# Transformer layer with convolution, block attention, memory attention and an MLP

A Trainium2 kernel in Tile, and a series of changes to it. Each change is traced through the code, then its result is given.

The kernel runs its large projections as seven-product block multiplications: each product `g` has 28 steps, four per entry of `order`, and every fp32 operand is split into a high and a low part for `pe`. `put` and `after` place jobs at steps: `ahead` runs the splits and sums of a step before its matmul, in the order in which they were put, and `behind` and `later` run loads, norms and stores after it. Weights, activations and operands live in 20 `pg` pages, with smaller `w4` and `s2` tiles and eight PSUM banks. `act` makes the high parts, `dve` and `pool` the low parts and sums, and `sp` issues the loads and stores. The code order fixes which value each job reads; the waits between engines are generated from the tracked accesses of each tile.

## The inputs

The reference program's inputs, by name, type and shape:

~~~text
x: float32 [1, 2048, 1024]
mem: float32 [1, 256, 1024]
g_mix: float32 [1024]
w_in: float32 [1024, 3072]
conv_w: float32 [3, 512]
g_attn_out: float32 [512]
g_conv_out: float32 [512]
w_out: float32 [1024, 1024]
g_xattn: float32 [1024]
g_mem: float32 [1024]
w_q_mem: float32 [1024, 1024]
w_kv_mem: float32 [1024, 2048]
w_o_mem: float32 [1024, 1024]
g_mlp: float32 [1024]
w_up: float32 [1024, 4096]
w_down: float32 [4096, 1024]
g_final: float32 [1024]
~~~

## The kernel

This version passes the check below. Parts that the changes do not touch are left out, as marked.

~~~python
import concourse.bass as bass
from concourse import mybir
F32 = mybir.dt.float32
F32R = mybir.dt.float32r
AF = mybir.ActivationFunctionType
OP = mybir.AluOpType
AX = mybir.AxisListType
PSUM = bass.MemoryType.PSUM
T, D, FF, J = 2048, 1024, 4096, 256
KC = D // 128
NTB = T // 512
HT = 1024
EPS = 1e-6
NEG = -1e30
NPAGE, NW, NS = 20, 6, 10
def f(ap):
    return ap.bitcast(F32)
class Later:
    def __init__(self):
        self.t, self.n, self.todo = 0, 0, []
    def at(self, d, fn, *args):
        self.todo.append((self.t + d, self.n, fn, args))
        self.n += 1
    def tick(self):
        self.t += 1
        due = sorted(x for x in self.todo if x[0] <= self.t)
        self.todo = [x for x in self.todo if x[0] > self.t]
        for _, _, fn, args in due:
            fn(*args)
    def flush(self):
        while self.todo:
            self.tick()
def body(tc, a, out):
    with tc.manual_schedule():
        _body(tc, a, out)
def _body(tc, a, out):
    nc = tc.nc
    pe, dve, act, pool, sp = nc.tensor, nc.vector, nc.scalar, nc.gpsimd, nc.sync
    cp = tc.alloc_tile_pool(name="const", bufs=1)
    dp = tc.alloc_tile_pool(name="dram", bufs=1, space=bass.MemoryType.DRAM)
    mp = tc.alloc_tile_pool(name="main", bufs=1)
    pp = tc.alloc_tile_pool(name="psum", bufs=1, space=PSUM)
    lt = Later()
    later, tick = lt.at, lt.tick
    def page(shape, dt=F32):
        return mp.tile(shape, dt, name="pg", tag="pg", bufs=NPAGE)
    def w4(shape, dt=F32):
        return mp.tile(shape, dt, name="w4", tag="w4", bufs=NW)
    def s2(shape, dt=F32):
        return mp.tile(shape, dt, name="s2", tag="s2", bufs=NS)
    def bank(shape=(128, 512)):
        return pp.tile(list(shape), F32, name="ps", tag="ps", bufs=8)
    def const(name, shape):
        t = cp.tile(shape, F32, name=name)
        sp.dma_start(t, a[name])
        return t
    vd = dp.tile([3, T, 512], F32, name="vd")
    qkd = dp.tile([4, 4, 128, T], F32, name="qkd")
    bgd = dp.tile([NTB, 128, 4, 512], F32, name="bgd")
    ud = dp.tile([2, 128, 4, 512], F32, name="ud")
    cvd = dp.tile([4, 128, T], F32, name="cvd")
    atd = dp.tile([4, 128, T], F32, name="atd")
    x1d = dp.tile([KC, 128, T], F32, name="x1d")
    aqd = dp.tile([2, 2, 128, 4, 512], F32, name="aqd")
    wbd = dp.tile([2, 2, 128, 4, 512], F32, name="wbd")
    ptd = dp.tile([2, 2, 2, 128, 4, 512], F32, name="ptd")
    x2d = dp.tile([KC, 128, T], F32, name="x2d")
    memd = dp.tile([128, KC, J], F32, name="memd")
    mzd = dp.tile([4, 2, 3, 2, T], F32, name="mzd")
    btd = dp.tile([4, 3, 2, T], F32, name="btd")
    def split(hi, lo, src, eng=None):
        act.activation(hi, src, AF.Copy)
        (eng or dve).tensor_tensor(lo, src, f(hi), OP.subtract)
    def mm3(ps, items):
        n = len(items)
        for i, (wh, wl, xh, xl) in enumerate(items):
            pe.matmul(ps, wh, xh, start=i == 0, stop=False)
            pe.matmul(ps, wh, xl, start=False, stop=False)
            pe.matmul(ps, wl, xh, start=False, stop=i == n - 1)
    def rsqrt(dst, src, n, width):
        tmp = cp.tile([128, 32], F32, name="tmp", bufs=2)
# ... lines 82 to 89 left out
    def rows(acc):
        st = bank()
        n = acc.shape[1] // 128
        for j in range(n):
            pe.matmul(st[:, j:j + 1], acc[:, j * 128:j * 128 + 128], ones, start=True, stop=True)
        return st[:, :n]
    def bcast(r):
        rb = bank()
        n = r.shape[1]
        for j in range(n):
            pe.transpose(rb[:, j * 128:j * 128 + 128], r[:, j:j + 1].to_broadcast([128, 128]), ident)
        return rb[:, :n * 128]
    def rvec():
        return cp.tile([128, 8], F32, name="rvec", bufs=4)
    def addsq(acc, c, eng=None):
        if acc is None:
            acc = s2([128, c.shape[1]])
            act.activation(acc, c, AF.Square)
            return acc
        sq = s2([128, c.shape[1]])
        act.activation(sq, c, AF.Square)
        (eng or pool).tensor_tensor(acc, acc, sq, OP.add)
        return acc
    class Weights:
        def __init__(self, srcs, deep):
            self.srcs, self.deep, self.raw, self.hl = srcs, deep, {}, {}
        def load(self, i):
            if i >= len(self.srcs) or i in self.raw:
                return
            i -= i % 2
            t = page([128, 2, KC, 128])
            for j in range(2):
                self.raw[i + j] = t[:, j]
                sp.dma_start(t[:, j], self.srcs[i + j].rearrange("p (k c) -> p k c", k=KC))
        def split(self, i):
            if i < len(self.srcs) and i not in self.hl:
                self.load(i)
                self.hl[i] = w4([128, KC, 128], F32R), w4([128, KC, 128], F32R)
                for j, e in enumerate((dve if i else pool, pool)):
                    split(*(t_[:, 4 * j:4 * j + 4] for t_ in (*self.hl[i], self.raw[i])), e)
        def get(self, i):
            for d in range(2 + self.deep):
                self.split(i + d)
            for d in range(2, 5):
                self.load(i + d)
            return self.hl[i]
    order = (1, 2, 6, 7, 4, 5, 3)
    QUAD = [(0, 0), (0, 1), (1, 0), (1, 1)]
    DST = {1: (0, 0), 2: (0, 0), 6: (0, 1), 7: (1, 1), 4: (1, 0), 5: (1, 1), 3: (0, 1)}
    DONE = (2, 4, 5, 3)
    KIND = dict(enumerate(["vg", "ux", "qk"] * 2 + [None] * 2 + ["w", "w", "s", "s", "o", "o"] + ["up", "down"] * 8, -2))
    NS_ = len(KIND) - 2
    KEEP = {g: kd in ("ux", "qk", "up") or g == 1 for g, kd in KIND.items()}
    BQ = {g: {} for g in KIND}
    WQ, WP, OP_, S2_, TS, C = {}, {}, {}, {}, {}, {}
    LOOK = 4
    bk, pss, OUT = {}, {}, {}
    WSUM = ({3: (-2, -1, 4, 5), 2: (-2, -1, 4, 5), 1: (14, 15, 16, 17), 4: (18, 19, 20, 21)},
            {3: (-2, -1, 2, 4), 2: (-2, 0, 3, 5), 1: (10, 13, 14, 17), 4: (18, 19, 20, 21)})
    OSUM = ({3: (0, 1, 2, 3), 2: (0, 1, 2, 3), 4: (6, 7, 8, 9), 1: (10, 11, 12, 13)},
            {3: (7, 7, 8, 8), 4: (11, 11, 12, 12), 1: (15, 15, 16, 16)})
    def w_load(g, i, j):
        WQ[g, i, j] = t_ = page([128, 4, 512])
        kd = KIND[g]
        if kd == "s":
            for m in range(4):
                t0 = g % 2 * HT + i * 512 + m * 128
                sp.dma_start(t_[:, m].rearrange("p (k c) -> p k c", k=4),
                             x1d[4 * j:4 * j + 4, :, t0:t0 + 128].rearrange("k p c -> p k c"))
        elif kd == "o":
            sp.dma_start(t_, wbd[i, j])
        else:
            src, r = {"vg": ("w_in", 0), "ux": ("w_in", 8), "qk": ("w_in", 16), "w": ("w_out", 0)}.get(kd, ("w_" + kd, (g - 12) // 2 % 4 * 8))
            if kd == "w":
                j = 1 - j
            sp.dma_start(t_, a[src][r + 4 * i:r + 4 * i + 4, :, j * 512:j * 512 + 512].rearrange("m p c -> p m c"))
    def w_hi(n):
        g, r = divmod(n, 28)
        p, m = order[r // 4], r % 4
        src = S2_[m] if p in (6, 3) else WQ[g, *{1: (0, 0), 2: (0, 1), 7: (0, 0), 4: (1, 1), 5: (1, 0)}[p]][:, m]
        if KIND[g] == "vg" and m > 1:
            WP[n] = t_ = page([128, 2, 4, 256], F32R) if m == 2 else WP[n - 1]
            hi, lo = (t_[:, l, :, m % 2 * 128:m % 2 * 128 + 128] for l in range(2))
            src = src.rearrange("p (k c) -> p k c", k=4)
        else:
            WP[n] = t_ = w4([128, 2, 4, 128], F32R)
            hi, lo = (t_[:, l].rearrange("p k c -> p (k c)") for l in range(2))
        act.activation(hi, src, AF.Copy)
        WP["lo", n] = lo, src, hi
    def w_lo(n, eng):
        lo, src, hi = WP.pop(("lo", n))
        eng.tensor_tensor(lo, src, f(hi), OP.subtract)
    def w_sum(g, i, m):
        a11, a12, a21, a22 = (WQ[g, i_, j][:, m] for i_, j in QUAD)
        eng = pool if g == 6 and m > 1 else dve
        if i == 3:
            eng.tensor_tensor(a11, a11, a21, OP.subtract)
        if i == 2:
            S2_[m] = s2([128, 512])
            eng.tensor_tensor(S2_[m], a22, a11, OP.subtract)
        if i == 1:
            dve.tensor_tensor(a21, a21, a22, OP.add)
        if i == 4:
            dve.tensor_tensor(S2_[m], a12, S2_[m], OP.subtract)
    def o_sum(g, i, k):
        b11, b12, b21, b22 = (BQ[g][q][:, k] for q in QUAD)
        if g == -2:
            x, kx, y, op, to = {3: (b22, 4, b12, OP.subtract, b12), 2: (b11, 0, b12, OP.add, b11),
                                4: (b21, 4, b11, OP.subtract, b21), 1: (b22, 4, b11, OP.subtract, b11)}[i]
            dve.scalar_tensor_tensor(to, x, g_mix[:, kx + k:kx + k + 1], y, op0=OP.mult, op1=op)
            return
        if KEEP[g]:
            x, y, op = {3: (b12, b11, OP.subtract), 4: (b21, b12, OP.subtract), 1: (b22, b12, OP.subtract)}[i]
            to = TS[g, i, k] = s2([128, 512])
        else:
            x, y, op, to = {3: (b22, b12, OP.subtract, b12), 2: (b11, b12, OP.add, b11),
                            4: (b21, b11, OP.subtract, b21), 1: (b22, b11, OP.subtract, b11)}[i]
        dve.tensor_tensor(to, x, y, op)
    def o_hi(o, k):
        g, r = divmod(o, 7)
        p = order[r]
        if k == 0:
            OP_[o] = [page([128, 4, 512], F32R) for l in range(2)]
        if KEEP[g] and p in (7, 4, 5):
            src = TS[g, {7: 3, 4: 4, 5: 1}[p], k]
        else:
            q = ({1: (0, 0), 2: (1, 0), 6: (0, 1), 3: (1, 1)} if KEEP[g] else
                 {1: (0, 0), 2: (1, 0), 6: (0, 0), 7: (0, 1), 4: (1, 0), 5: (0, 0), 3: (1, 1)})[p]
            src = BQ[g][q][:, k]
        hi, lo = (OP_[o][l][:, k] for l in range(2))
        gk = {1: k, 2: 4 + k, 3: 4 + k}.get(p) if g == -2 else None
        if gk is None:
            act.activation(hi, src, AF.Copy)
        else:
            act.activation(hi, src, AF.Copy, scale=g_mix[:, gk:gk + 1])
        OP_["lo", o, k] = lo, src, hi, gk
    def o_lo(o, k, eng):
        lo, src, hi, gk = OP_.pop(("lo", o, k))
        if gk is None:
            eng.tensor_tensor(lo, src, f(hi), OP.subtract)
        else:
            eng.scalar_tensor_tensor(lo, src, g_mix[:, gk:gk + 1], f(hi), op0=OP.mult, op1=OP.subtract)
    plan, post = {}, {}
    def put(n, *job):
        plan.setdefault(n, []).append(job)
    def after(n, *job):
        post.setdefault(n, []).append(job)
    def w_eng(n):
        g = n // 28
        return dve if n % 4 == 1 and (KIND[g] in ("ux", "up", "down") and g != 19 or g == 10) else pool
    steps = [n for n in range(-56, NS_ * 28) if KIND[n // 28]]
    W0, V0 = 6 * 28, -56
    def w_at(n):
        if W0 <= n < W0 + 4:
            return W0 + (-2, -1, 0, 0)[n - W0], W0 + (-1, 0, 0, 1)[n - W0]
        if V0 + 8 <= n < V0 + 12:
            return (V0 + 7 + (n - V0 - 8) // 2,) * 2
        return n - LOOK, n - LOOK + 1
    def o_at(n, k):
        if n == V0:
            return n - 4, n - 4
        if n == V0 + 8:
            return (V0 + 6 + k // 2,) * 2
        return n - 4 + k // 2, n - 3 + k // 2
    for n in steps:
        put(w_at(n)[0], w_hi, n)
        if n % 4 == 0:
            for k in range(4):
                put(o_at(n, k)[0], o_hi, n // 4, k)
    put(V0 + 4, lambda: x_half())
    for n in steps:
        put(w_at(n)[1], w_lo, n, w_eng(n))
        if n % 4 == 0:
            for k in range(4):
                put(o_at(n, k)[1], o_lo, n // 4, k, dve)
    for g in KIND:
        if KIND[g]:
            for fn, tab in ((w_sum, WSUM[KEEP[g]]), (o_sum, OSUM[KEEP[g]])):
                for i, ds in tab.items():
                    for m, d in enumerate(ds):
                        if g == 6 and i in (2, 3):
                            d = (1, 2, 4, 5)[m] if fn is w_sum else (3, 3, 4, 4)[m]
                        if g == -2 and i in (2, 3):
                            d = (6 if fn is w_sum else 5) + m // 2
                        if g == -2 and fn is o_sum and i == 4:
                            d = 8 + m
                        put(28 * g + d, fn, g, i, m)
        if KIND[g] and g + 1 < NS_ and KIND[g + 1]:
            for d, q in ((13, (0, 0)), (19, (1, 1)), (21, (1, 0)), (22, (0, 1))):
                after(28 * g + d, w_load, g + 1, *q)
    def ahead(n):
        for fn, *args in plan.pop(n, ()):
            fn(*args)
    def behind(n):
        for fn, *args in post.pop(n, ()):
            fn(*args)
    def done(n):
        g, r = divmod(n, 28)
        OUT[KIND[g]](g, order[r // 4], r % 4, pss.pop(n))
    def step(n, prev=True):
        if prev:
            done(n - 1)
        ahead(n)
        pss[n] = mlp_mm(n)
        behind(n)
        tick()
# ... lines 296 to 318 left out
    def half(hf, j):
        return slice(hf * HT + j * 512, hf * HT + j * 512 + 512)
    acc_ = {}
    def square(key, y, eng):
        sq = s2([128, 512])
        act.activation(sq, y, AF.Square)
        if key not in acc_:
            acc_[key] = sq
        else:
            later(1, eng.tensor_tensor, acc_[key], acc_[key], sq, OP.add)
    def dma(dst, src):
        sp.dma_start(dst, src)
    XH = [{}, {}]
    BQ.update({-1: XH[0], 0: XH[0], 1: XH[1], 2: XH[1], 3: XH[1]})
    XR, rx, rbx = BQ[-2], {}, {}
    def h_load(to, hf, i, j):
        to[i, j] = page([128, 4, 512])
        sp.dma_start(to[i, j], a["xT"][:, 4 * i:4 * i + 4, half(hf, j)])
    WQ[-2, 0, 0] = page([128, 4, 512])
    XR[0, 0] = page([128, 4, 512])
    g_mix = cp.tile([128, KC], F32, name="g_mix")
    sp.dma_start(WQ[-2, 0, 0][:, 0], a["w_in"][0, :, :512])
    for k in range(4):
        sp.dma_start(XR[0, 0][:, k], a["xT"][:, k, :512])
        if k == 0:
            sp.dma_start(g_mix, a["g_mix"])
    for m in range(1, 4):
        sp.dma_start(WQ[-2, 0, 0][:, m], a["w_in"][m, :, :512])
    ones = cp.tile([128, 1], F32, name="ones")
    dve.memset(ones, 1.0)
    dummy = cp.tile([128, 1], F32, name="dummy")
    act.activation(dummy, ones, AF.Sqrt)
    WQ[-2, 0, 1] = page([128, 4, 512])
    sp.dma_start(WQ[-2, 0, 1][:, 0], a["w_in"][0, :, 512:])
    h_load(XR, 0, 1, 0)
    for m in range(1, 4):
        sp.dma_start(WQ[-2, 0, 1][:, m], a["w_in"][m, :, 512:])
    h_load(XR, 0, 0, 1)
    h_load(XR, 0, 1, 1)
    w_load(-2, 1, 0)
    WQ[-2, 1, 1] = page([128, 4, 512])
    for m in range(4):
        sp.dma_start(WQ[-2, 1, 1][:, m], a["w_in"][4 + m, :, 512:])
    ident = const("ident", [128, 128])
    g_ac = const("g_ac", [128, KC])
    g_x = const("g_xattn", [128, KC])
    g_mem = const("g_mem", [128, KC])
    g_mlp = const("g_mlp", [128, KC])
    g_fin = const("g_final", [128, KC])
    cw = const("conv_w", [128, 4, 3])
    r1 = cp.tile([128, 16], F32, name="r1")
    r1s = cp.tile([128, 16], F32, name="r1s")
    ss2 = cp.tile([128, 16], F32, name="ss2")
    rc = cp.tile([128, 16], F32, name="rc")
    X01 = XR[0, 1]
    def x_half():
        XR[0, 1] = page([128, 4, 512])
        for k in range(4):
            act.activation(XR[0, 1][:, k], X01[:, k], AF.Copy, scale=g_mix[:, k:k + 1])
    def h_sq(hf, i, j, k):
        x = XH[1][i, j] if hf else X01 if (i, j) == (0, 1) else XR[i, j]
        square(("x", hf, j), x[:, k], pool)
    def h_rows(hf, j):
        st = rows(acc_["x", hf, j])
        rx[hf, j] = rvec()
        rsqrt(rx[hf, j][:, :4], st, 4, D)
    def h_rb(hf, j):
        rbx[hf, j] = s2([128, 512])
        act.activation(rbx[hf, j], bcast(rx[hf, j][:, :4]), AF.Copy)
    def h_scale(hf, i, j, k):
        x = XH[hf][i, j][:, k]
        dve.scalar_tensor_tensor(x, x, g_mix[:, 4 * i + k:4 * i + k + 1], rbx[hf, j], op0=OP.mult, op1=OP.mult)
    def h_sum(hf, k):
        b11, b12, b21, b22 = (XH[hf][q][:, k] for q in QUAD)
        dve.tensor_tensor(b12, b22, b12, OP.subtract)
        dve.tensor_tensor(b12, b11, b12, OP.add)
    def store_v(b, i, vs):
        a_, rr = divmod(b, 4)
        cs = slice(i * 256, i * 256 + 256)
        sp.dma_start(vd[2, b * 128:b * 128 + 128, cs], vs)
        sp.dma_start(vd[1].rearrange("(n rr a u) c -> rr a n u c", n=4, rr=4, a=4)[rr, a_][:, :, cs], vs)
        sp.dma_start(vd[0].rearrange("(n r u) c -> r n u c", n=16, r=16)[b][:, :, cs], vs)
# ... lines 401 to 411 left out
    def vg_done(g, i, j, m):
# ... lines 413 to 415 left out
            if hf == 0:
                dve.tensor_tensor(c[:, m], c[:, m], rbx[0, j], OP.mult)
            if m == 1:
                later(1, dma, bgd[2 * hf + j, :, 2 * i:2 * i + 2], c[:, 0:2])
            return
        for t in range(2):
            b = 2 * m - 4 + t
            vs = c[:, m, t * 256:t * 256 + 256]
            if hf == 0:
                act.activation(vs, vs, AF.Copy, scale=rx[0, j][:, b:b + 1])
            later(1, store_v, hf * 8 + j * 4 + b, i, vs)
    for i, j, ds in ((0, 0, (2, 2, 3, 3)), (1, 0, (6, 6, 7, 7)), (1, 1, (8, 8, 9, 9)), (0, 1, (10, 10, 11, 11))):
        for k in range(4):
            after(V0 + ds[k], h_sq, 0, i, j, k)
    for d, fn, j in ((10, h_rows, 0), (11, h_rb, 0), (13, h_rows, 1), (14, h_rb, 1)):
        after(V0 + d, fn, 0, j)
    for hf, n, q in ((0, V0, {(0, 0): 12, (1, 0): 16, (1, 1): 19, (0, 1): 21}),
                     (1, 0, {(0, 0): 5, (1, 0): 7, (1, 1): 15, (0, 1): 17})):
        for (i, j), d in q.items():
            after(n + d, h_load, XH[hf], hf, i, j)
        for i, j, ds in ((0, 0, (17, 18, 19, 20)), (1, 0, (21, 22, 23, 24)), (1, 1, (26, 26, 27, 27)), (0, 1, (28, 28, 29, 30))):
            for k in range(4):
                after(n + ds[k], h_scale, hf, i, j, k)
        for k in range(4):
            after(n + 29 + k, h_sum, hf, k)
    for i, j, d in ((0, 0, 8), (1, 0, 10), (1, 1, 18), (0, 1, 20)):
        for k in range(4):
            after(d + k // 2, h_sq, 1, i, j, k)
    for d, fn, j in ((15, h_rows, 0), (16, h_rb, 0), (24, h_rows, 1), (25, h_rb, 1)):
        after(d, fn, 1, j)
    U, BG, CY = {}, {}, {}
    def ux_out(g, p, m, ps):
        hf = (g + 1) // 3
        i, j = DST[p]
        if i == 0 or j:
            if (g, i, j) not in C:
                C[g, i, j] = page([128, 4, 512])
            c = C[g, i, j][:, m]
        if p in (1, 6, 7):
            act.activation(c, ps, AF.Copy)
        elif p == 4:
            c = C[g, 0, 0][:, m]
            dve.tensor_tensor(c, ps, c, OP.mult)
        else:
            dve.tensor_tensor(c, ps, c, OP.add)
            if p == 3:
                dve.tensor_tensor(c, c, C[g, 1, 1][:, m], OP.mult)
        if p in (4, 3) and m == 3:
            U[hf, j] = C[g, 0, j]
            if hf == 0:
                later(1, dma, ud[j], U[hf, j])
    def qk_split(g, i, j, m, src):
# ... lines 468 to 470 left out
        act.activation(t_[:, 0], src, AF.Copy)
        later(1, dve.tensor_tensor, t_[:, 1], src, f(t_[:, 0]), OP.subtract)
        for l in range(2):
            later(1 + l, dma, qkd[m, 2 * i + l, :, half(g // 3, j)], f(t_[:, l]))
# ... lines 475 to 488 left out
    def u_load(j):
        U[0, j] = page([128, 4, 512])
        sp.dma_start(U[0, j], ud[j])
    def bg_load(hf, j):
        BG[hf, j] = page([128, 4, 512])
        sp.dma_start(BG[hf, j], bgd[2 * hf + j])
# ... lines 495 to 502 left out
    def conv(hf, j, c):
# ... lines 504 to 509 left out
        for i in (1, 0):
            later(2 - i, conv_tap, y, u, before[:, before.shape[1] - 256 + 128 * i:], cw[:, c, i:i + 1])
        later(2, (pool if hf == j else dve).tensor_tensor, y, y, BG[hf, j][:, c], OP.mult)
        later(3, square, ("c", tb), y, pool)
        if c == 3:
            later(3, dma, cvd[:, :, half(hf, j)].rearrange("c p t -> p c t"), CY[tb])
            later(6, conv_rows, tb)
    def conv_tap(y, u, before, w):
        n = before.shape[1]
        dve.scalar_tensor_tensor(y[:, n:], u[:, :512 - n], w, y[:, n:], op0=OP.mult, op1=OP.add)
        dve.scalar_tensor_tensor(y[:, :n], before, w, y[:, :n], op0=OP.mult, op1=OP.add)
    def conv_rows(tb):
        rsqrt(rc[:, tb * 4:tb * 4 + 4], rows(acc_["c", tb]), 4, 512)
    for n, fn, *args in ((57, u_load, 0), (57, u_load, 1), (58, bg_load, 0, 1), (80, bg_load, 1, 0), (95, bg_load, 1, 1),
                         (111, u_edge), (106, u_load, 0), (108, bg_load, 0, 0)):
        after(n, fn, *args)
    for (hf, j), ds in {(0, 1): (60, 63, 66, 70), (1, 0): (85, 88, 91, 94), (1, 1): (103, 105, 107, 109),
                        (0, 0): (117, 118, 119, 121)}.items():
        for c in range(4):
            after(ds[c], conv, hf, j, c)
    mem = {}
    def mem_load(src):
        mem["x"] = page([128, KC, J])
        sp.dma_start(mem["x"], src)
    def mk(k):
        return mem["x"][:, k]
    def mem_sum(k):
        mem["acc"] = addsq(mem.get("acc"), mk(k), dve)
    def mem_rows():
        st = rows(mem["acc"])
        mem["r"] = rvec()
        rsqrt(mem["r"][:, :2], st, 2, D)
    def mem_scale(k):
        if k == 0:
            mem["rb"] = bcast(mem["r"][:, :2])
        dve.scalar_tensor_tensor(mk(k), mk(k), g_mem[:, k:k + 1], mem["rb"], op0=OP.mult, op1=OP.mult)
        if k == 7:
            later(2, dma, memd, mem["x"])
    def mem_pages():
        mem["hl"] = [page([128, KC, J], F32R) for l in range(2)]
    def mem_split(k):
        split(mem["hl"][0][:, k], mem["hl"][1][:, k], mk(k), pool)
    WS2 = Weights([a["w_kv"][i] for i in range(8)] + [a["w_qT"][i] for i in range(8)], True)
    for n, fn, *args in ((32, mem_load, a["memT"]), (40, mem_rows), (94, mem_load, memd), (98, mem_pages),
                         (98, WS2.load, 0), (106, WS2.load, 2), (109, WS2.load, 4), (108, WS2.split, 0), (110, WS2.split, 1)):
        after(n, fn, *args)
    for k in range(KC):
        after(34 + k // 2, mem_sum, k)
        after(41 + k // 1, mem_scale, k)
        after(103 + k // 2, mem_split, k)
    for n in range(V0 - 4, V0):
        ahead(n)
    for n in range(V0, 4 * 28):
        step(n, n > V0)
    done(4 * 28 - 1)
    K, QT, VT = {}, {}, {}
    def load_q(pr):
        for h in range(2):
            QT[pr, 2, h] = t_ = page([128, T], F32R)
            for l in range(2):
                sp.dma_start(f(t_[l * 64:l * 64 + 64]), qkd[pr, l, h * 64:h * 64 + 64])
    def order_q(pr, pat, b):
        h, b = divmod(b, 4)
        if b == 0:
            QT[pr, pat, h] = page([128, T], F32R)
        src, to = f(QT[pr, 2, h])[:, b * 512:b * 512 + 512], QT[pr, pat, h]
        if pat:
            to = to.rearrange("p (n rr a u) -> p a rr n u", n=4, rr=4, a=4)[:, b]
            pool.tensor_copy(to, src.rearrange("p (rr n u) -> p rr n u", rr=4, n=4))
        else:
            to = to.rearrange("p (n b r u) -> p b r n u", n=16, b=4, r=4)[:, b]
            src = src.rearrange("p (r n u) -> p r n u", r=4, n=16)
            if b % 2:
                act.activation(to, src, AF.Copy)
            else:
                dve.tensor_copy(to, src)
    def load_k(pr, h, i):
        K[pr, h, i] = t_ = page([128, T], F32R)
        src = qkd[pr, 2 + i, h * 64:h * 64 + 64]
        sp.dma_start(f(t_[0:64]), src)
        if pr:
            sp.dma_start(f(t_[64:128]), src)
    def dup_k(h, i):
        dve.tensor_copy(K[0, h, i][64:128], f(K[0, h, i][0:64]))
    def load_v(pr, pat):
        VT[pr, pat] = t_ = page([128, 16, 128])
        sp.dma_start(t_, vd[pat].rearrange("(b q) c -> q b c", q=128)[:, :, pr * 128:pr * 128 + 128])
# ... lines 597 to 601 left out
    QO = (0, 2, 4, 6, 8, 9, 11, 13)
    def halves(t_, pat):
        if pat == 1:
            return t_.rearrange("p (a h u) -> p h a u", a=4, h=2)
        return t_.rearrange("p (r h u) -> p h r u", r=16, h=2)
    def first(pat, b):
        return pat == 2 or (pat == 1 and b < 4) or (pat == 0 and b == 0)
    def qk(i):
        pr, pat, b = units[i]
        if pat == 2 and b == 0:
            stat[pr] = cp.tile([128, 2, 96], F32, name="stat", bufs=2)
# ... lines 613 to 620 left out
        kj = {(1, 10): 0, (1, 13): 1, (0, 1): 2, (0, 4): 3}.get((pat, b))
        if kj is not None and pr < 3:
            load_k(pr + 1, kj // 2, kj % 2)
        S = bank()
        Sm = s2([128, 512])
        P = s2([128, 512])
# ... lines 627 to 667 left out
    def kblocks(i):
        pr, pat, b = units[i]
        if first(pat, b):
            return [(0, b)]
        return [(0, b - 4 if pat == 1 else b - 1), (1, b)]
# ... lines 673 to 683 left out
    def pv(i):
# ... lines 685 to 691 left out
        V = VT[pr, pat]
# ... lines 693 to 708 left out
    def comb_t(pr):
        cb["s"] = ts_ = w4([128, 2, 128])
        for i in range(2):
            tp = bank()[:96, :128]
            pe.transpose(tp, stat[pr][:, i], ident)
            dve.tensor_copy(ts_[:96, i], tp)
# ... lines 715 to 722 left out
    def comb_ld(pr):
        cb["w"] = w4([128, 14, 32])
        for i in range(2):
            sp.dma_start(cb["w"][:, i * 3:i * 3 + 3],
                         mzd[pr, i].rearrange("p h t -> p (h t)").rearrange("p (g c) -> g p c", c=32))
    def comb_w(pr, part, eng):
        w = cb["w"]
        M, e, ez = w[:, 12], w[:, 6:9], w[:, 9:12]
        if part == 0:
            dve.tensor_tensor(M, w[:, 0], w[:, 1], OP.min)
            dve.tensor_tensor(M, M, w[:, 2], OP.min)
            for i in range(3):
                eng.tensor_tensor(e[:, i], M, w[:, i], OP.subtract)
        if part == 1:
            act.activation(e, e, AF.Exp)
# ... lines 738 to 744 left out
    def comb_bt(pr):
        sp.dma_start(btd[pr].rearrange("p h t -> p (h t)").rearrange("p (g c) -> g p c", c=32), cb["w"][:, 6:9])
    def comb_tb(pr, tb, eng, bts):
        ts = slice(tb * 512, tb * 512 + 512)
        N = [NT[pr, i] for i in range(3)]
# ... lines 750 to 770 left out
    def combine(pr):
        last = pr == 3
        eng = dve if last else pool
        for d, fn in zip((1, 1, 4) if last else (1, 2, 4), (comb_t, comb_st, comb_ld)):
            later(d, fn, pr)
        for i in range(3):
            later((4, 5, 5)[i] if last else 8 + 2 * i, comb_w, pr, i, eng)
        later(6 if last else 14, comb_bt, pr)
        for tb in range(NTB):
            if last:
                later((6, 8, 11, 15)[tb], comb_ldb, pr, tb, dve if tb < 2 else pool, 3, 10)
            else:
                later(15 + 5 * tb, comb_ldb, pr, tb, pool, 2, 8)
    yb = {}
    def y_load(i, tb):
# ... lines 786 to 794 left out
    def y_sum(i, tb):
        d = yb[i, tb]
        acc = None
        for k in range(4):
            acc = addsq(acc, d["k"][k], dve)
        d["acc"] = acc
    def y_rows(i, tb):
        d = yb[i, tb]
        st = rows(d["acc"])
        d["r"] = rvec()[:, :4]
        rsqrt(d["r"], st, 4, 512)
    def y_rb(i, tb):
        d = yb[i, tb]
        d["rb"] = bcast(d["r"])
    def y_k(i, tb, k):
        d = yb[i, tb]
        dve.scalar_tensor_tensor(d["y"][:, k], d["k"][k], g_ac[:, 4 * i + k:4 * i + k + 1], d["rb"],
                                 op0=OP.mult, op1=OP.mult)
    def y_scale(i, tb, t0, step=0):
        later(t0, y_rb, i, tb)
        for k in range(4):
            later(t0 + step * k, y_k, i, tb, k)
    A = {}
    K5 = [page([128, KC, J], F32R) for l in range(2)]
    def fold_q(t):
# ... lines 820 to 827 left out
        for fc in range(KC):
# ... lines 829 to 832 left out
            if e and fc % 2:
                for i in range(2):
                    fk = fc - 1 + i
                    to = A[fk // 4, h // 2][:, fk % 4, h % 2 * J:h % 2 * J + J]
                    src, g = bk["f"][fc // 2][:, i * J:i * J + J], g_x[:, fk:fk + 1]
                    if fc % 4 == 1:
                        act.activation(to, src, AF.Copy, scale=g)
                    else:
                        dve.tensor_scalar(to, src, g, None, OP.mult)
        if e and h % 2:
            for i in range(2):
                later(1 if h == 1 else 14 + 4 * i, dma, aqd[i, h // 2], A[i, h // 2])
    def mem_proj(t, w, KV, eng):
        ps = bank()[:, :J]
        mm3(ps, [(w[0][:, k], w[1][:, k], mem["hl"][0][:, k], mem["hl"][1][:, k]) for k in range(KC)])
        split(KV[0][:, t], KV[1][:, t], ps, eng)
# ... lines 849 to 867 left out
    WS = Weights([a["w_kv"][i] for i in range(8, 16)] + [a["w_o"][i] for i in range(8)], True)
    for i in range(len(units) + 4):
        if i % 2 == 0:
            for fn, d in ((qk, 0), (tr, 2), (pv, 4)):
                for u in (i - d, i - d + 1):
                    if (2 if fn is qk else 0) <= u < len(units):
                        fn(u)
                        if fn is pv and units[u][1:] == (0, 15):
                            combine(units[u][0])
        if i == 192 - 40:
            later(18, WS.load, 0)
            later(20, mem_load, memd)
            later(22, WS.load, 2)
            later(24, y_load, 1, 0)
            later(26, y_load, 1, 1)
            later(30, mem_pages)
            for k in range(KC):
                later(31 + k // 2, mem_split, k)
            later(36, WS.split, 0)
            later(41, w_load, 6, 0, 0)
            later(42, w_load, 6, 0, 1)
            later(42, WS.load, 4)
            later(43, WS.load, 6)
        tick()
    R = {}
    def r_load(g, i, j):
        R[g, i, j] = page([128, 4, 512])
        ts = half(g % 2, j)
        sp.dma_start(R[g, i, j], a["xT"][:, 4 * i:4 * i + 4, ts] if g < 8 else
                     x1d[4 * i:4 * i + 4, :, ts].rearrange("k p t -> p k t"))
    def x1_rows(tb, acc):
        st = rows(acc)
        rsqrt(r1[:, tb * 4:tb * 4 + 4], st, 4, D)
        dve.tensor_scalar(r1s[:, tb * 4:tb * 4 + 4], r1[:, tb * 4:tb * 4 + 4], -1.0 / 16, None, OP.mult)
        dve.tensor_scalar(r1[:, tb * 4:tb * 4 + 4], r1[:, tb * 4:tb * 4 + 4], 1.0 / 16, None, OP.mult)
    def x2_rows(tb, acc):
        st = rows(acc)
        dve.tensor_copy(ss2[:, tb * 4:tb * 4 + 4], st)
    def res_out(g, p, m, ps):
        t = g % 2
        i, j = DST[p]
        y = R[g, i, j][:, m]
        dve.tensor_tensor(y, ps, y, OP.add)
        if p in DONE:
            square((g, j), y, pool)
            if m == 3:
                later(1, dma, (x1d if g < 8 else x2d)[4 * i:4 * i + 4, :, half(t, j)].rearrange("k p t -> p k t"), R[g, i, j])
            if (p, m) in ((4, 3), (3, 3)):
                later(3, x1_rows if g < 8 else x2_rows, 2 * t + j, acc_[g, j])
    PT = {}
    def b_load(g, i, j):
        BQ[g][i, j] = page([128, 4, 512])
        sp.dma_start(BQ[g][i, j], aqd[i, j] if g < 10 else ptd[g - 10, i, j])
    def soft_out(g, p, m, ps):
        i, j = DST[p]
        if (g, i, j) not in C:
            C[g, i, j] = page([128, 4, 512])
        P = C[g, i, j][:, m]
        if p in (1, 6, 7):
            act.activation(P, ps, AF.Copy)
            return
        c = g % 2 * 8 + i * 4 + m
        sm = cp.tile([128, 8], F32, name="small", bufs=6)
        P2, ps2 = (t_.rearrange("p (h j) -> p h j", h=2) for t_ in (P, ps))
        if p == 4:
            dve.tensor_reduce(sm[:, 0:2], ps2, op=OP.max, axis=AX.X)
        else:
            for h in range(2):
                dve.tensor_tensor_reduce(P2[:, h], ps2[:, h], P2[:, h], 1.0, -3e38, OP.add, OP.max, sm[:, h:h + 1])
# ... lines 937 to 942 left out
    def soft_norm(P2, sm):
        dve.reciprocal(sm[:, 6:8], sm[:, 4:6])
        for h in range(2):
            dve.tensor_scalar(P2[:, h], P2[:, h], sm[:, 6 + h:7 + h], None, OP.mult)
# ... lines 947 to 955 left out
    X, Y = [{}, {}], {}
    ssr = {}
    FIN = 14
    def x_load(hf, i, j):
        X[hf][i, j] = page([128, 4, 512])
        sp.dma_start(X[hf][i, j], x2d[4 * i:4 * i + 4, :, half(hf, j)].rearrange("k p t -> p k t"))
    def x_rs(hf):
        ssr[hf] = rvec()
        rsqrt(ssr[hf], ss2[:, hf * 8:hf * 8 + 8], 8, D)
    def x_rb(hf, j):
        ssr["rb", hf, j] = bcast(ssr[hf][:, j * 4:j * 4 + 4])
    def x_scale(hf, j, k):
        x = X[hf][k // 4, j][:, k % 4]
        dve.scalar_tensor_tensor(x, x, g_mlp[:, k:k + 1], ssr["rb", hf, j], op0=OP.mult, op1=OP.mult)
    def x_sum(hf, k):
        b11, b12, b21, b22 = (X[hf][i, j][:, k] for i, j in QUAD)
        dve.tensor_tensor(b12, b22, b12, OP.subtract)
        dve.tensor_tensor(b12, b11, b12, OP.add)
    def y_in(hf, i, j):
        Y[hf, i, j] = page([128, 4, 512])
        sp.dma_start(Y[hf, i, j], x2d[4 * i:4 * i + 4, :, half(hf, j)].rearrange("k p t -> p k t"))
# ... lines 977 to 990 left out
    def fin_rows(hf, j):
        st = rows(acc_["y", hf, j])
        ssr["f", hf, j] = rvec()
        rsqrt(ssr["f", hf, j][:, :4], st, 4, D)
    def fin_rb(hf, j):
        ssr["fb", hf, j] = bcast(ssr["f", hf, j][:, :4])
    def fin_m(hf, j, k):
        y = Y[hf, k // 4, j][:, k % 4]
        dve.scalar_tensor_tensor(y, y, g_fin[:, k:k + 1], ssr["fb", hf, j], op0=OP.mult, op1=OP.mult)
        if k % 4 == 3:
            sp.dma_start(out[k - 3:k + 1, :, half(hf, j)].rearrange("k p t -> p k t"), Y[hf, k // 4, j])
    def final(hf, j):
        later(1, fin_rows, hf, j)
        d = 2 if hf else FIN
        later(d, fin_rb, hf, j)
        for k in range(KC):
            later(d + 1 + (k // 2 if hf else k), fin_m, hf, j, k)
    def down_out(g, p, m, ps):
# ... lines 1009 to 1012 left out
        if q == 3 and p in DONE:
            square(("y", hf, j), y, dve if hf and j and p == 3 else pool)
            if (p, m) in ((4, 3), (3, 3)):
                later(1, final, hf, j)
# ... lines 1017 to 1022 left out
    def y_put(i, tb):
        BQ[6 + tb // 2][1 - i, tb % 2] = yb[i, tb]["y"]
# ... lines 1025 to 1037 left out
    XLD = {(0, 0): 4, (1, 0): 6, (1, 1): 12, (0, 1): 13}
    XSC = {(0, 0): (9, 11, 13, 15), (1, 0): (20, 21, 22, 23), (1, 1): (21, 22, 23, 24), (0, 1): (27, 28, 29, 30)}
# ... lines 1040 to 1056 left out
    B = {}
    V5 = [page([128, KC, J], F32R) for l in range(2)]
    def fold_o(t):
# ... lines 1060 to 1062 left out
        if h % 2 == 0 and e == 1:
            for i in range(2):
                B[i, h // 2] = page([128, 4, 512])
        wh, wl = WS.get(8 + t)
        vh, vl = V5[0][:, t], V5[1][:, t]
        for jb in range(2):
            jl = slice(jb * 128, jb * 128 + 128)
            for nh in range(2):
                ns = slice(nh * 4, nh * 4 + 4)
                ps = bk["f"][jb][nh]
                for j, (st_, mv) in enumerate(((vh, wh), (vh, wl), (vl, wh))):
                    pe.matmul(ps, st_[:, jl], mv[:, ns], start=e == 0 and j == 0, stop=e == 1 and j == 2)
                if e:
                    k = h % 2 * 2 + jb
                    to = B[nh, h // 2].rearrange("p m (k c) -> p m k c", k=4)[:, :, k]
                    src = ps.rearrange("p (m c) -> p m c", m=4)
                    if nh:
                        dve.tensor_copy(to, src)
                    else:
                        act.activation(to, src, AF.Copy)
        if e and h % 2:
            for i in range(2):
                later(1 if h == 1 else 3 + i, dma, wbd[i, h // 2], B[i, h // 2])
    for t in range(16):
        n = W0 + t - 16
        if t == 2:
            WS.load(8)
        if t in (3, 5):
            w_load(6, 1, int(t == 5))
        if t in (1, 3):
            y_scale(1, t // 2, 1, 1)
        if t == 7:
            for i, tb in ((0, 0), (0, 1)):
                y_load(i, tb)
            for i, tb in ((1, 0), (1, 1), (0, 0), (0, 1)):
                y_put(i, tb)
            for tb in range(2):
                later(5 + 3 * tb, y_sum, 0, tb)
                later(7 + 3 * tb, y_rows, 0, tb)
                y_scale(0, tb, 9 + 3 * tb)
        ahead(n)
        if t < 8:
            mem_proj(t, WS.get(t), V5, dve)
        else:
            fold_o(t - 8)
        behind(n)
        tick()
    for n in range(W0, NS_ * 28 - 1):
        step(n, n > W0)
# ... lines 1112 to 1115 left out
    bk["st"] = bank()
    rv, sq, rbs = ([mk_() for _ in range(2)] for mk_ in (rvec, lambda: s2([128, 256]), lambda: s2([128, 256])))
    rbp = [None] * 2
    def last_mm(h, mid=None):
        cs = slice(h * 256, h * 256 + 256)
        y = Y[1, 0, 1][:, 3, cs]
        dve.tensor_tensor(y, mlp_mm(n, cs, mid), y, OP.add)
        act.activation(sq[h], y, AF.Square)
    def last_rows(h):
        st = bk["st"]
        for j in range(2):
            c = 2 * h + j
            pe.matmul(st[:, c:c + 1], acc_["y", 1, 1][:, c * 128:c * 128 + 128], ones, start=True, stop=False)
            pe.matmul(st[:, c:c + 1], sq[h][:, j * 128:j * 128 + 128], ones, start=False, stop=True)
        rsqrt(rv[h][:, :2], st[:, 2 * h:2 * h + 2], 2, D)
    def last_rb(h):
        rbp[h] = bcast(rv[h][:, :2])
        act.activation(rbs[h], rbp[h], AF.Copy)
    def last_out(h, *work):
        cs = slice(h * 256, h * 256 + 256)
        hs = slice(HT + 512 + h * 256, HT + 768 + h * 256)
        for (i, j), eng in work:
            for m in (2 * j, 2 * j + 1):
# ... lines 1139 to 1141 left out
                else:
                    eng.tensor_tensor(y, y, rbs[h] if eng is pool else rbp[h], OP.mult)
            k = 4 * i + 2 * j
            sp.dma_start(out[k:k + 2, :, hs].rearrange("k p t -> p k t"), Y[1, i, 1][:, 2 * j:2 * j + 2, cs])
    last_mm(0)
    last_mm(1, lambda: last_rows(0))
    last_rb(0)
    last_out(0, ((0, 0), dve), ((1, 0), pool))
    last_rows(1)
    last_rb(1)
    last_out(0, ((0, 1), dve), ((1, 1), pool))
    last_out(1, ((0, 0), dve), ((1, 1), pool), ((0, 1), dve), ((1, 0), dve))
    lt.flush()
    pp.release()
# ... lines 1156 to 1158 left out
def _layouts(inp):
# ... lines 1160 to 1164 left out
    def feat(m):
        return np.ascontiguousarray(m.reshape(-1, 128, m.shape[1]).transpose(1, 0, 2))
    def mtiles(w):
        k, m = w.shape
        return np.ascontiguousarray(w.reshape(k // 128, 128, m // 128, 128).transpose(2, 1, 0, 3)
                                    .reshape(m // 128, 128, k))
    def col(g):
        return np.ascontiguousarray(g.reshape(-1, 128).T)
    o["xT"] = feat(n["x"][0].T[:, perm])
    o["memT"] = feat(n["mem"][0].T)
    w = n["w_in"]
    t = mtiles(w)
    o["w_in"] = np.ascontiguousarray(t[[12, 13, 8, 9, 14, 15, 10, 11, *range(16, 24), *range(8)]])
    o["w_out"] = mtiles(n["w_out"])
    o["w_kv"] = mtiles(n["w_kv_mem"])
# ... lines 1180 to 1188 left out
    def mask(qi, ki, kb, cur):
        ok = ((kb == cur - 1) & (ki >= qi)) | ((kb == cur) & (ki <= qi))
        return np.where(ok, np.float32(0), np.float32(NEG)).astype(np.float32)
# ... lines 1192 to 1204 left out
def kernel(**inputs):
# ... lines 1206 to 1211 left out
    aps = {n: nc.dram_tensor(n, v.shape, mybir.dt.from_np(v.dtype), kind="ExternalInput").ap()
           for n, v in arrays.items()}
    out = nc.dram_tensor("out_0_dram", (KC, 128, T), F32, kind="ExternalOutput").ap()
# ... lines 1215 to 1222 left out
~~~

## The check

Each version is built for the chip and then run in the instruction-level simulator with its race detector on. The run must end, and the outputs must be finite and agree with the reference within bounds. A version can fail by a data race (a PSUM bank conflict among them), a semaphore race, a deadlock, NaN or inf, wrong values, a read of memory that it has not written, or a refusal by the build. The simulator fills memory that was never written with NaN and refuses most reads of bytes that still belong to an earlier tile. Tile gives a tile its slot at its first write; tiles of one tag take their slots in the order in which the code first writes them, while other ready work may be reordered; a deadlock over slots is found when the kernel is built.

## Change 1, to the kernel above

~~~diff
--- before.py
+++ after.py
@@ -270,7 +270,7 @@
                         if g == 6 and i in (2, 3):
                             d = (1, 2, 4, 5)[m] if fn is w_sum else (3, 3, 4, 4)[m]
                         if g == -2 and i in (2, 3):
-                            d = (6 if fn is w_sum else 5) + m // 2
+                            d = (4 if fn is w_sum else 6) + m // 2
                         if g == -2 and fn is o_sum and i == 4:
                             d = 8 + m
                         put(28 * g + d, fn, g, i, m)
~~~

For the first product, the change issues the `w_sum` jobs for `i` of 2 and 3 two steps earlier and the matching `o_sum` jobs one step later. Two things are to be checked: whether each `w_sum` that overwrites `WQ[-2, 0, 0]` follows every read of its old value, and whether each `o_sum` result in `XR[0, 0]` is written before `o_hi` and `o_lo` read it.

Product 1 is split from `WQ[-2, 0, 0]` by `w_hi` at V0-4 to V0-1 and by `w_lo` at V0-3 to V0. `w_sum` with `i` of 3 now overwrites that page at V0+4 and V0+5, and its next splits, for product 7, start at V0+8. `S2_[m]` is read at V0+7 and V0+8. The first place holds.

For product 6 `o_at` returns `(V0 + 6 + k // 2,) * 2`, so `o_hi` and `o_lo` read `XR[0, 0]` at V0+6 for `k` of 0 and 1 and at V0+7 for 2 and 3. The new `d` puts the `o_sum` of the same `k` at exactly those steps. `ahead` runs a step's jobs in the order of their `put`, and the loops over `steps` put every split before the loop over `KIND` puts a sum.

Each split therefore copies the raw input, and `gk` of None applies no `g_mix` to it. Product 6 multiplies `S2_` by an unsummed quarter of `x`, and `DST` carries that into the output: finite but wrong.

Verdict: it gives wrong values.

Result: the version gave wrong values.

~~~text
output 0 (1, 2048, 1024): relative error 1.026e+00 (under 2e-2 is asked for); farthest at (0, 85, 755): -5.582156658172607 for 11.22082233428955
~~~

## Change 2, to the kernel above

~~~diff
--- before.py
+++ after.py
@@ -181,12 +181,11 @@
         eng.tensor_tensor(lo, src, f(hi), OP.subtract)
     def w_sum(g, i, m):
         a11, a12, a21, a22 = (WQ[g, i_, j][:, m] for i_, j in QUAD)
-        eng = pool if g == 6 and m > 1 else dve
         if i == 3:
-            eng.tensor_tensor(a11, a11, a21, OP.subtract)
+            dve.tensor_tensor(a11, a11, a21, OP.subtract)
         if i == 2:
             S2_[m] = s2([128, 512])
-            eng.tensor_tensor(S2_[m], a22, a11, OP.subtract)
+            dve.tensor_tensor(S2_[m], a22, a11, OP.subtract)
         if i == 1:
             dve.tensor_tensor(a21, a21, a22, OP.add)
         if i == 4:
@@ -204,7 +203,7 @@
         else:
             x, y, op, to = {3: (b22, b12, OP.subtract, b12), 2: (b11, b12, OP.add, b11),
                             4: (b21, b11, OP.subtract, b21), 1: (b22, b11, OP.subtract, b11)}[i]
-        dve.tensor_tensor(to, x, y, op)
+        (pool if g == 6 and k == 3 else dve).tensor_tensor(to, x, y, op)
     def o_hi(o, k):
         g, r = divmod(o, 7)
         p = order[r]
@@ -1085,10 +1084,8 @@
                 later(1 if h == 1 else 3 + i, dma, wbd[i, h // 2], B[i, h // 2])
     for t in range(16):
         n = W0 + t - 16
-        if t == 2:
-            WS.load(8)
-        if t in (3, 5):
-            w_load(6, 1, int(t == 5))
+        if t in (2, 4):
+            w_load(6, 1, t // 2 - 1)
         if t in (1, 3):
             y_scale(1, t // 2, 1, 1)
         if t == 7:
~~~

The change puts all of `w_sum` on `dve`, gives `o_sum` to `pool` for `g == 6` and `k == 3`, drops `WS.load(8)`, and issues `w_load(6, 1, ...)` at `t` of 2 and 4. Two things are to be checked: whether the new first-write order of the `pg` pages lets every slot be released in time, and whether `o_hi` and `o_lo` read the `pool` sums only once written.

`w_load(6, 1, 0)` now comes at `t` of 2 and `w_load(6, 1, 1)` at 4, followed by page 8 through `self.load(i + d)` in `WS.get(4)`. All three are `sp` loads from DRAM inputs and, apart from their place in the order of `sp`, wait only for a slot. `get` splits three indices, so the last reader of page 0, `split(1)`, is issued by `get(0)`, that of page 2, `split(3)`, by `get(1)`, and that of page 4, `split(5)`, by `get(3)`. Three pages are read out before `t` of 4 asks for the third new one. Those splits read neither `WQ[6, 1, j]`, first read by `w_sum` at W0+1, nor page 8, first split in `get(6)`, so no circle closes.

For `k` of 3 the `pool` sums stand at W0+4 (`i` of 3 and 2), W0+9 (4) and W0+13 (1). `o_hi` reads their results at W0+5 and W0+9, at W0+13, and at W0+17, and each `o_lo` comes one step later. Every read is traced after its sum, and the wait across engines follows from that tracked write. The `w_sum` jobs keep their steps, so the same tracked accesses order them on `dve`.

Verdict: it passes the check.

Result: the version passed the check.

## Change 3, on top of change 2

~~~diff
--- before.py
+++ after.py
@@ -203,7 +203,7 @@
         else:
             x, y, op, to = {3: (b22, b12, OP.subtract, b12), 2: (b11, b12, OP.add, b11),
                             4: (b21, b11, OP.subtract, b21), 1: (b22, b11, OP.subtract, b11)}[i]
-        (pool if g == 6 and k == 3 else dve).tensor_tensor(to, x, y, op)
+        dve.tensor_tensor(to, x, y, op)
     def o_hi(o, k):
         g, r = divmod(o, 7)
         p = order[r]
@@ -242,20 +242,20 @@
         if W0 <= n < W0 + 4:
             return W0 + (-2, -1, 0, 0)[n - W0], W0 + (-1, 0, 0, 1)[n - W0]
         if V0 + 8 <= n < V0 + 12:
-            return (V0 + 7 + (n - V0 - 8) // 2,) * 2
+            return (V0 + 5 + (n - V0 - 8) // 2,) * 2
         return n - LOOK, n - LOOK + 1
     def o_at(n, k):
         if n == V0:
             return n - 4, n - 4
         if n == V0 + 8:
-            return (V0 + 6 + k // 2,) * 2
+            return (n - 1 + k // 2,) * 2
         return n - 4 + k // 2, n - 3 + k // 2
     for n in steps:
         put(w_at(n)[0], w_hi, n)
         if n % 4 == 0:
             for k in range(4):
                 put(o_at(n, k)[0], o_hi, n // 4, k)
-    put(V0 + 4, lambda: x_half())
+    put(V0 + 6, lambda: x_half())
     for n in steps:
         put(w_at(n)[1], w_lo, n, w_eng(n))
         if n % 4 == 0:
@@ -269,7 +269,7 @@
                         if g == 6 and i in (2, 3):
                             d = (1, 2, 4, 5)[m] if fn is w_sum else (3, 3, 4, 4)[m]
                         if g == -2 and i in (2, 3):
-                            d = (6 if fn is w_sum else 5) + m // 2
+                            d = (4 if fn is w_sum else 6) + m // 2
                         if g == -2 and fn is o_sum and i == 4:
                             d = 8 + m
                         put(28 * g + d, fn, g, i, m)
@@ -352,12 +352,10 @@
     h_load(XR, 0, 1, 0)
     for m in range(1, 4):
         sp.dma_start(WQ[-2, 0, 1][:, m], a["w_in"][m, :, 512:])
+    w_load(-2, 1, 0)
+    w_load(-2, 1, 1)
     h_load(XR, 0, 0, 1)
     h_load(XR, 0, 1, 1)
-    w_load(-2, 1, 0)
-    WQ[-2, 1, 1] = page([128, 4, 512])
-    for m in range(4):
-        sp.dma_start(WQ[-2, 1, 1][:, m], a["w_in"][4 + m, :, 512:])
     ident = const("ident", [128, 128])
     g_ac = const("g_ac", [128, KC])
     g_x = const("g_xattn", [128, KC])
@@ -432,7 +430,7 @@
                      (1, 0, {(0, 0): 5, (1, 0): 7, (1, 1): 15, (0, 1): 17})):
         for (i, j), d in q.items():
             after(n + d, h_load, XH[hf], hf, i, j)
-        for i, j, ds in ((0, 0, (17, 18, 19, 20)), (1, 0, (21, 22, 23, 24)), (1, 1, (26, 26, 27, 27)), (0, 1, (28, 28, 29, 30))):
+        for i, j, ds in ((0, 0, (16, 17, 18, 19)), (1, 0, (20, 21, 22, 23)), (1, 1, (24, 25, 26, 27)), (0, 1, (27, 28, 29, 30))):
             for k in range(4):
                 after(n + ds[k], h_scale, hf, i, j, k)
         for k in range(4):
@@ -440,7 +438,7 @@
     for i, j, d in ((0, 0, 8), (1, 0, 10), (1, 1, 18), (0, 1, 20)):
         for k in range(4):
             after(d + k // 2, h_sq, 1, i, j, k)
-    for d, fn, j in ((15, h_rows, 0), (16, h_rb, 0), (24, h_rows, 1), (25, h_rb, 1)):
+    for d, fn, j in ((13, h_rows, 0), (14, h_rb, 0), (22, h_rows, 1), (23, h_rb, 1)):
         after(d, fn, 1, j)
     U, BG, CY = {}, {}, {}
     def ux_out(g, p, m, ps):
@@ -912,7 +910,7 @@
             if m == 3:
                 later(1, dma, (x1d if g < 8 else x2d)[4 * i:4 * i + 4, :, half(t, j)].rearrange("k p t -> p k t"), R[g, i, j])
             if (p, m) in ((4, 3), (3, 3)):
-                later(3, x1_rows if g < 8 else x2_rows, 2 * t + j, acc_[g, j])
+                later(2, x1_rows if g < 8 else x2_rows, 2 * t + j, acc_[g, j])
     PT = {}
     def b_load(g, i, j):
         BQ[g][i, j] = page([128, 4, 512])
~~~

The change returns `o_sum` to `dve` and retimes first-product sums, splits and `x_half`, the first weight loads, `h_scale`, `h_rows`, `h_rb` and `x1_rows`/`x2_rows`. Two things are to be checked: whether `x_half`, `o_sum` and `o_hi` still touch `XR[0, 1]` and `XR[0, 0]` in producer-before-consumer order, and whether the reordered `pg`, `w4` and `s2` tiles find slots without a circular wait.

`put(V0 + 6, lambda: x_half())` stands before the sums in the plan, so `XR[0, 1]` is the scaled page when `o_sum` reads it at V0+6 and V0+7. Product 6 splits `XR[0, 0]` by `(n - 1 + k // 2,) * 2`, at V0+7 and V0+8, one step behind each sum and ahead of the matmul of V0+8. `S2_[m]`, written at V0+4 and V0+5, is split at V0+5 and V0+6.

At V0+7 the `pg` tag holds eight weight and input pages, the `x_half` page, two `OP_` pairs, two `WP` pages and the output page `c` of products 1 and 2: at most 16 of 20. Products 2 and 6 hold at most four of six `w4` tiles. At step 16 four `S2_`, four `TS` and `rbx[1, 0]` take nine of ten `s2` slots, the accumulator having been read by `h_rows` at 13. No first write has to wait in a circle.

The squares of `XH[1]` end at steps 11 and 21, before `h_rows` at 13 and 22; `h_rb` at 14 and 23 precedes `h_scale` from 16 and 24. `x1_rows` at two ticks follows the add queued at one.

Verdict: it passes the check.

Result: the version passed the check.

## Change 4, to the kernel above

~~~diff
--- before.py
+++ after.py
@@ -353,12 +353,10 @@
     h_load(XR, 0, 1, 0)
     for m in range(1, 4):
         sp.dma_start(WQ[-2, 0, 1][:, m], a["w_in"][m, :, 512:])
+    w_load(-2, 1, 0)
+    w_load(-2, 1, 1)
     h_load(XR, 0, 0, 1)
     h_load(XR, 0, 1, 1)
-    w_load(-2, 1, 0)
-    WQ[-2, 1, 1] = page([128, 4, 512])
-    for m in range(4):
-        sp.dma_start(WQ[-2, 1, 1][:, m], a["w_in"][4 + m, :, 512:])
     ident = const("ident", [128, 128])
     g_ac = const("g_ac", [128, KC])
     g_x = const("g_xattn", [128, KC])
~~~

The change loads `WQ[-2, 1, 0]` and `WQ[-2, 1, 1]` ahead of `XR[0, 1]` and `XR[1, 1]`, the second weight page by one `w_load` instead of four DMAs. Two things are to be checked: whether `w_load(-2, 1, 1)` fills the page with the same `w_in` rows and columns as before, and whether the new order of first writes to `pg` leaves every later page a slot.

For `g` of -2, `KIND` is "vg", so `w_load` takes `src, r` as "w_in" and 0. With `i` and `j` of 1 the source is rows 4 to 7 and columns 512 to 1023 of `a["w_in"]`, rearranged "m p c -> p m c". The removed loop copied `a["w_in"][4 + m, :, 512:]` into `[:, m]` for `m` of 0 to 3, and the rows of `w_in` are `D`, 1024 long, so `512:` ends at the same column. The same four blocks of 128 by 512 floats land in the same places, and `w_load` sets the same key of `WQ`.

Eight pages, four of `WQ` and four of `XR`, are loaded here before the first `ahead(V0 - 4)`. The `pg` tag has 20 slots, so all eight get one at once in any order. Later first writes keep their order, and the last readers stay put: `w_lo` of product 5 at V0+20 for `WQ[-2, 1, 0]`, `w_sum` at V0+17 for `WQ[-2, 1, 1]`, `h_sq` at V0+11 for `X01`. Every later page meets the same holders and the same releases.

Verdict: it passes the check.

Result: the version passed the check.

## Change 5, to the kernel above

~~~diff
--- before.py
+++ after.py
@@ -256,7 +256,7 @@
         if n % 4 == 0:
             for k in range(4):
                 put(o_at(n, k)[0], o_hi, n // 4, k)
-    put(V0 + 4, lambda: x_half())
+    put(V0 + 6, lambda: x_half())
     for n in steps:
         put(w_at(n)[1], w_lo, n, w_eng(n))
         if n % 4 == 0:
~~~

The change issues `x_half`, which replaces `XR[0, 1]` with a copy scaled by `g_mix`, two steps later. Two things are to be checked: whether every first-product `o_sum` that reads or writes `XR[0, 1]` runs after `x_half` has put the scaled page there, and whether `X01` still holds the unscaled input when `x_half` and `h_sq` read it.

`o_sum` with `g == -2` and `i` of 3 and 2 runs at V0+5 for `k` of 0 and 1, and at V0+6 for 2 and 3. Its entry `(b22, 4, b12, OP.subtract, b12)` multiplies only `b22` by `g_mix`; `b12`, which is `XR[0, 1]`, has to be scaled already. `x_half` now runs at V0+6. At V0+5 `XR[0, 1]` is still the page that `X01` names, so for `k` of 0 and 1 an unscaled `b12` is subtracted, and `i` of 2 adds that result into `b11`. Only `k` of 2 and 3 find the scaled page.

The sum works in place, so it has replaced `X01[:, 0]` and `X01[:, 1]`. At V0+6 `x_half` multiplies these two by `g_mix` into the new page, which product 7 splits from V0+8. At V0+10 `h_sq` squares them in place of the input, so `rx[0, 1]` and `rbx[0, 1]` come from a wrong sum of squares. Everything read has been written, and the output is finite but wrong.

Verdict: it gives wrong values.

Result: the version gave wrong values.

~~~text
output 0 (1, 2048, 1024): relative error 1.000e+00 (under 2e-2 is asked for); farthest at (0, 406, 503): -4.592370510101318 for 11.543453216552734
~~~

## Change 6, to the kernel above

~~~diff
--- before.py
+++ after.py
@@ -913,7 +913,7 @@
             if m == 3:
                 later(1, dma, (x1d if g < 8 else x2d)[4 * i:4 * i + 4, :, half(t, j)].rearrange("k p t -> p k t"), R[g, i, j])
             if (p, m) in ((4, 3), (3, 3)):
-                later(3, x1_rows if g < 8 else x2_rows, 2 * t + j, acc_[g, j])
+                later(2, x1_rows if g < 8 else x2_rows, 2 * t + j, acc_[g, j])
     PT = {}
     def b_load(g, i, j):
         BQ[g][i, j] = page([128, 4, 512])
@@ -1085,10 +1085,8 @@
                 later(1 if h == 1 else 3 + i, dma, wbd[i, h // 2], B[i, h // 2])
     for t in range(16):
         n = W0 + t - 16
-        if t == 2:
-            WS.load(8)
-        if t in (3, 5):
-            w_load(6, 1, int(t == 5))
+        if t in (2, 4):
+            w_load(6, 1, t // 2 - 1)
         if t in (1, 3):
             y_scale(1, t // 2, 1, 1)
         if t == 7:
~~~

The change issues `x1_rows` and `x2_rows` one tick earlier, drops `WS.load(8)`, and issues the two `w_load(6, 1, ...)` calls at `t` of 2 and 4. Two things are to be checked: whether `acc_[g, j]` holds its last square before `rows` reads it, and whether the new order of `pg` first writes, with weight page 8 loaded inside `WS.get`, lets every slot be released in time.

`square` issues the `act` Square at once and queues the `pool` add with `later(1, ...)`; `res_out` queues the rows with `later(2, ...)` in the same call. The add is therefore traced one tick before the rows. Each key collects eight squares, products 2 and 4 for `j` of 0, products 5 and 3 for `j` of 1. The first is the accumulator itself, seven adds follow, and `(4, 3)` and `(3, 3)` mark the eighth square. The matmuls of `rows` wait for the seventh add. Each `tb` writes its own four columns of `r1` or `ss2` in one call, so an earlier write overtakes no read.

The new `pg` order is `WQ[6, 1, 0]` at `t` of 2, then at `t` of 4 `WQ[6, 1, 1]` and, in `WS.get(4)` with `d` of 4, page 8. By then `split(1)`, `split(3)` and `split(5)` have been issued by `get(0)`, `get(1)` and `get(3)`, so pages 0, 2 and 4 are read out: three slots for three loads. None of these splits reads a new page, and page 8 is there for `split(8)` in `get(6)`.

Verdict: it passes the check.

Result: the version passed the check.

## Change 7, on top of change 6

~~~diff
--- before.py
+++ after.py
@@ -204,7 +204,7 @@
         else:
             x, y, op, to = {3: (b22, b12, OP.subtract, b12), 2: (b11, b12, OP.add, b11),
                             4: (b21, b11, OP.subtract, b21), 1: (b22, b11, OP.subtract, b11)}[i]
-        dve.tensor_tensor(to, x, y, op)
+        (pool if g == 6 and k == 3 else dve).tensor_tensor(to, x, y, op)
     def o_hi(o, k):
         g, r = divmod(o, 7)
         p = order[r]
@@ -913,7 +913,7 @@
             if m == 3:
                 later(1, dma, (x1d if g < 8 else x2d)[4 * i:4 * i + 4, :, half(t, j)].rearrange("k p t -> p k t"), R[g, i, j])
             if (p, m) in ((4, 3), (3, 3)):
-                later(2, x1_rows if g < 8 else x2_rows, 2 * t + j, acc_[g, j])
+                later(3, x1_rows if g < 8 else x2_rows, 2 * t + j, acc_[g, j])
     PT = {}
     def b_load(g, i, j):
         BQ[g][i, j] = page([128, 4, 512])
~~~

The change gives `o_sum` to `pool` for `g == 6` and `k == 3`, and puts `x1_rows` and `x2_rows` back to three ticks. Two things are to be checked: whether the in-place `pool` sums in `BQ[6]` are ordered against the `o_hi` and `o_lo` reads of those pages, and whether `acc_[g, j]` keeps its `s2` slot until `rows` reads it without blocking later `s2` tiles.

For `k` of 3 the sums run at W0+4 (`i` of 3 and 2), W0+9 (4) and W0+13 (1). The old values are split before that: `(0, 0)` for product 1 by W0-2, `(1, 0)` for product 2 by W0+2. `o_hi` reads the new `(0, 0)` at W0+5, `(0, 1)` at W0+9, `(1, 0)` at W0+13 and the second `(0, 0)` at W0+17, and `o_lo` follows one step later. Every sum and split is a tracked access, so the waits between `pool`, `act` and `dve` follow this order. At W0+4 the second `pool` sum reads what the first wrote, and the same tracked accesses order the two on `pool`.

The last square of `acc_[6, 0]` is issued in step W0+20, its add one tick on, and `rows` reads it at the end of W0+22. `KEEP` is false there, so no `TS` tiles exist: four `S2_`, two accumulators, one `sq` and two tiles of a `y_sum` are nine of ten slots. `rows` takes no `s2` tile itself, so nothing blocks.

Verdict: it passes the check.

Result: the version passed the check.

## Change 8, to the kernel above

~~~diff
--- before.py
+++ after.py
@@ -181,12 +181,11 @@
         eng.tensor_tensor(lo, src, f(hi), OP.subtract)
     def w_sum(g, i, m):
         a11, a12, a21, a22 = (WQ[g, i_, j][:, m] for i_, j in QUAD)
-        eng = pool if g == 6 and m > 1 else dve
         if i == 3:
-            eng.tensor_tensor(a11, a11, a21, OP.subtract)
+            dve.tensor_tensor(a11, a11, a21, OP.subtract)
         if i == 2:
             S2_[m] = s2([128, 512])
-            eng.tensor_tensor(S2_[m], a22, a11, OP.subtract)
+            dve.tensor_tensor(S2_[m], a22, a11, OP.subtract)
         if i == 1:
             dve.tensor_tensor(a21, a21, a22, OP.add)
         if i == 4:
~~~

The change runs every `w_sum` on `dve`, where `g == 6` with `m > 1` formerly used `pool` for `i` of 2 and 3. Two things are to be checked: whether the `dve` write into `WQ[6, 0, 0]` waits for the `w_hi` and `w_lo` reads of its old value, and whether `S2_[m]` is written on `dve` before `w_hi` and `w_lo` read it.

`w_eng` gives `dve` no job of `g == 6`, so product 1's `w_lo` reads of `WQ[6, 0, 0]` are on `pool`, by `w_at` at W0-1, W0, W0 and W0+1 for `m` of 0 to 3. The `w_hi` reads stand no later than these. `w_sum` with `i` of 3 writes the same columns at W0+1, W0+2, W0+4 and W0+5. For `m` of 2 and 3 reader and writer are now on different engines, but the read is traced first on a tracked page, so the `dve` write gets a wait on it. The old value is read out before it goes.

`S2_[2]` and `S2_[3]` are written on `dve` at W0+4 and W0+5, after the `i` of 3 job of the same step. Product 6 reads them in `w_hi` at W0+6 and W0+7 and in `w_lo` a step later. The `i` of 4 rewrite on `dve` stands at W0+20 and W0+21, and product 3 splits at W0+22 and W0+23. No job changes its step, so the `s2` tiles are first written in the same order, and the fp32 subtraction is the same one.

Verdict: it passes the check.

Result: the version passed the check.
